# A change to a kernel

A Trainium2 kernel in raw Bass for eight cores. Each change is traced through the code before it is run; then its result is given, and at the end why.

## The inputs

From the reference program:

~~~python
D_MODEL = 1024
BATCH = 4
SEQ = 8192
DEPTH = 1
MLA_HEADS = 8
MLA_Q_LORA = 256
MLA_KV_LORA = 128
MLA_NOPE = 64
MLA_ROPE = 32
MLA_V = 64
SWA_HEADS = 8
SWA_KV_HEADS = 2
SWA_HEAD_DIM = 64
WINDOW = 128
BLOCK = 128
REL_BUCKETS = 32
REL_MAX_DIST = 128
ROPE_THETA = 10000.0
EPS = 1e-6
MLA_WIDTH = MLA_HEADS * MLA_V
SWA_WIDTH = SWA_HEADS * SWA_HEAD_DIM
MIX_WIDTH = MLA_WIDTH + SWA_WIDTH
IN_SPLITS = (MLA_Q_LORA, MLA_KV_LORA, MLA_ROPE,
             SWA_HEADS * SWA_HEAD_DIM, SWA_KV_HEADS * SWA_HEAD_DIM, SWA_KV_HEADS * SWA_HEAD_DIM,
             MIX_WIDTH)
IN_WIDTH = sum(IN_SPLITS)
def setup_inputs(seed: int = 0) -> dict:
    key = jax.random.key(seed)
    ks = jax.random.split(key, 16)
    f32 = jnp.float32
    x = jax.random.normal(ks[0], (BATCH, SEQ, D_MODEL), f32)
    offset = jax.random.randint(ks[1], (BATCH, 1), 0, 1024, dtype=jnp.int32)
    positions = (offset + jnp.arange(SEQ, dtype=jnp.int32)[None, :]).astype(jnp.int32)
    norm_gain = 1.0 + 0.05 * jax.random.normal(ks[2], (DEPTH, D_MODEL), f32)
    w_in = jax.random.normal(ks[3], (DEPTH, D_MODEL, IN_WIDTH), f32) * D_MODEL ** -0.5
    q_a_norm = 1.0 + 0.05 * jax.random.normal(ks[4], (DEPTH, MLA_Q_LORA), f32)
    w_q_b = jax.random.normal(ks[5], (DEPTH, MLA_Q_LORA, MLA_HEADS * (MLA_NOPE + MLA_ROPE)), f32) * MLA_Q_LORA ** -0.5
    kv_a_norm = 1.0 + 0.05 * jax.random.normal(ks[6], (DEPTH, MLA_KV_LORA), f32)
    w_kv_b = jax.random.normal(ks[7], (DEPTH, MLA_KV_LORA, MLA_HEADS * (MLA_NOPE + MLA_V)), f32) * MLA_KV_LORA ** -0.5
    sinks = jax.random.normal(ks[8], (DEPTH, SWA_HEADS), f32)
    rel_bias = 0.5 * jax.random.normal(ks[9], (REL_BUCKETS, SWA_HEADS), f32)
    w_out = jax.random.normal(ks[10], (DEPTH, MIX_WIDTH, D_MODEL), f32) * MIX_WIDTH ** -0.5
    final_norm = 1.0 + 0.05 * jax.random.normal(ks[11], (D_MODEL,), f32)
    return {"x": x, "positions": positions, "norm_gain": norm_gain, "w_in": w_in,
            "q_a_norm": q_a_norm, "w_q_b": w_q_b, "kv_a_norm": kv_a_norm, "w_kv_b": w_kv_b,
            "sinks": sinks, "rel_bias": rel_bias, "w_out": w_out, "final_norm": final_norm}
~~~

## The kernel

This version passes the check below. Parts that the changes do not touch are left out, as marked.

~~~python
import math
from contextlib import ExitStack
import numpy as np
import concourse.bass as bass
import concourse.mybir as mybir
from concourse.bass_utils import run_bass_kernel_spmd
F32 = mybir.dt.float32
BF16 = mybir.dt.bfloat16
I32 = mybir.dt.int32
AF = mybir.ActivationFunctionType
ALU = mybir.AluOpType
D_MODEL = 1024
NKC = 8
IN_WIDTH = 2208
EPS = 1e-6
NEG = -30000.0
SBUF_BASE = 17408
SBUF_END = 229376
TWO_PI = 2.0 * math.pi
C1 = 6.28125
C2 = TWO_PI - C1
class Eng:
    def __init__(self, e):
        self.e = e
        self.passed = {}
    def wait_ge(self, sem, v):
        if v > self.passed.get(sem.name, 0):
            self.passed[sem.name] = v
            self.e.wait_ge(sem, v)
def t5_thresholds():
    n = np.arange(0, 512)
    nf = np.maximum(n, 1).astype(np.float32)
    large = 16 + (np.log(nf / np.float32(16)) / np.float32(math.log(128 / 16)) * np.float32(16)).astype(np.int32)
    large = np.minimum(large, 31)
    b = np.where(n < 16, n, large)
    return [int(np.min(n[b >= k])) for k in range(1, 32)]
def step_plan(NSL):
    NT = 2 * NSL
    out = []
    seq = [0]
    def put(t, *entry):
        seq[0] += 1
        out.append((t, seq[0], entry))
# ... lines 44 to 50 left out
    for j in range(NSL + 1):
# ... lines 52 to 84 left out
        L = sum(g[2] for g in groups)
        acc = base0
# ... lines 87 to 121 left out
RELEASE = {"ss": "rs", "kv": "kvn", "gate": "sg", "pv": "y"}
# ... lines 123 to 127 left out
    for pos, en in enumerate(plan):
        if en[0] in GROUPS:
# ... lines 130 to 143 left out
GROUPS = ("ss", "kv", "kr", "ks", "vs", "kvss", "ql", "qss", "qs", "qh", "gate", "sc", "pv", "eb")
def build(S):
    NSL = S // 1024
    NT = 2 * NSL
    TO = NSL * 512
    NB = max(1, NT // 4)
    SCALE = float((64 + 32) ** -0.5)
    nc = bass.Bass("TRN2", target_bir_lowering=False)
    def din(name, shape, dt=F32):
        return nc.dram_tensor(name, list(shape), dt, kind="ExternalInput").ap()
# ... lines 154 to 172 left out
    out_d = nc.dram_tensor("out", [TO, D_MODEL], F32, kind="ExternalOutput").ap()
    q_dram = nc.dram_tensor("q_spill", [NSL, 128, 8, 512], BF16, kind="Internal").ap()
    g_dram = nc.dram_tensor("g_spill", [NSL, 128, 8, 512], BF16, kind="Internal").ap()
    kr_dram = nc.dram_tensor("kr_spill", [32, S], BF16, kind="Internal").ap()
    tab_dram = nc.dram_tensor("tab_spill", [NT, 64, 512], F32, kind="Internal").ap()
    uid = [0]
    def SB(name, shape, dt, off):
        assert off % 32 == 0, (name, off)
        nb = int(np.prod(shape[1:])) * (2 if dt == BF16 else 4)
        assert SBUF_BASE <= off and off + nb <= SBUF_END, (name, off, nb)
        uid[0] += 1
        return nc.alloc_sbuf_tensor_at("%s_%d" % (name, uid[0]), list(shape), dt, offset=off)
    class Arena:
        def __init__(self, start, end):
            self.p = start
            self.end = end
        def get(self, name, shape, dt):
            nb = int(np.prod(shape[1:])) * (2 if dt == BF16 else 4)
            nb = (nb + 31) // 32 * 32
            t = SB(name, shape, dt, self.p)
            self.p += nb
            assert self.p <= self.end, (name, self.p, self.end)
            return t
    with ExitStack() as st:
        PSX = [st.enter_context(nc.psum_tensor("psx%d" % i, [128, 1024], F32)) for i in range(4)]
        def bank(i):
            return PSX[i // 2][:, (i % 2) * 512:(i % 2) * 512 + 512]
        def sem(name):
            return st.enter_context(nc.semaphore(name))
        ca = Arena(SBUF_BASE, SBUF_END)
        CONSTS = ca.get("consts", [128, 8], F32)
        G1 = ca.get("g1", [128, 8], F32)
        GQ = ca.get("gq", [128, 2], F32)
        GQS = ca.get("gqs", [128, 2], F32)
        GK = ca.get("gk", [128, 1], F32)
        EPSC = ca.get("eps", [128, 1], F32)
        PIH = ca.get("pih", [128, 1], F32)
        ONEC = ca.get("onec", [128, 1], F32)
        ESK = ca.get("esk", [128, 8], F32)
        VALID = ca.get("valid", [128, 1], F32)
        SS4 = ca.get("ss4", [128, 2, 4], F32)
        ONES = ca.get("ones", [128, 128], BF16)
        TRI = ca.get("tri", [128, 128], BF16)
        WKV = ca.get("wkv", [128, 1024], BF16)
        KVN = ca.get("kvn", [128, S], BF16)
        A0 = ca.p
        XT = [ca.get("xt%d" % i, [128, 8, 512], F32) for i in range(2)]
        HX = ca.get("hx", [128, 8, 512], BF16)
        SQ = ca.get("sq", [128, 8, 512], BF16)
        QST = ca.get("qst", [128, 8, 512], BF16)
        WA = ca.get("wa", [128, 8, 448], BF16)
        W2 = ca.get("w2", [128, 8, 256], BF16)
        WQ = ca.get("wq", [128, 2, 1024], BF16)
# ... lines 226 to 228 left out
        HO = [ca.get("ho%d" % i, [128, 8, 512], BF16) for i in range(2)]
        sg_off = ca.p
        SG = [ca.get("sg%d" % i, [128, 8, 512], BF16) for i in range(2)]
        IND = [SB("ind%d" % i, [96, 32, 128], BF16, sg_off + i * 8192) for i in range(2)]
        QS = [ca.get("qs%d" % i, [128, 4, 512], BF16) for i in range(2)]
        KS = [ca.get("ks%d" % i, [128, 1024], BF16) for i in range(2)]
        VS = [ca.get("vs%d" % i, [128, 8, 3, 64], BF16) for i in range(2)]
        EB = ca.get("eb", [128, 2, 8, 128], F32)
        tmp_off = ca.p
        PX = [ca.get("px%d" % i, [128, 512], F32) for i in range(2)]
        PS = [ca.get("ps%d" % i, [128, 512], BF16) for i in range(4)]
        RCS = ca.get("rcs", [128, 512], F32)
        GT = [ca.get("gt%d" % i, [128, 512], F32) for i in range(2)]
        YS = ca.get("ys", [128, 4, 128], BF16)
        RS = ca.get("rs", [128, 512], F32)
        TABO = ca.get("tabo", [128, 512], F32)
        TABX = ca.get("tabx", [128, 512], F32)
# ... lines 246 to 248 left out
        QN = ca.get("qn", [128, 2, 512], BF16)
        KRS = [ca.get("krs%d" % i, [32, 512], BF16) for i in range(2)]
        ta = Arena(tmp_off, ca.p)
        POSF = ta.get("posf", [128, 512], F32)
        ANG = ta.get("ang", [128, 512], F32)
        KI = ta.get("ki", [128, 512], I32)
        KF = ta.get("kf", [128, 512], F32)
        COS = ta.get("cos", [128, 512], F32)
        SIN = ta.get("sin", [128, 512], F32)
        POSI = SB("posi", [128, NB, 512], I32, sg_off - 8192)
        ea = Arena(ca.p, SBUF_END)
        pb_off = ea.p
        PB = ea.get("pb", [96, 256], I32)
        PBF = ea.get("pbf", [96, 256], F32)
        PQT = ea.get("pqt", [96, 128], F32)
        RBA = ea.get("rba", [96, 8], F32)
        RBB = ea.get("rbb", [96, 8], F32)
        RHI = ea.get("rhi", [96, 8], BF16)
        RMI = ea.get("rmi", [96, 8], BF16)
        RLO = ea.get("rlo", [96, 8], BF16)
        D96 = ea.get("d96", [96, 8], BF16)
        TI = ea.get("ti", [128, 128], I32)
        TF = ea.get("tf", [128, 128], F32)
        TM = [SB("tm%d" % t, [128, 128], F32, pb_off + t * 512) for t in range(2)]
        pa = Arena(A0, B0)
        KT = [pa.get("kt%d" % i, [128, S], BF16) for i in range(2)]
        VP = pa.get("vp", [128, S // 128, 3, 64], BF16)
        PT = [pa.get("pt%d" % i, [128, 2, 512], BF16) for i in range(3)]
        QR = [pa.get("qr%d" % i, [128, 2, 512], BF16) for i in range(4)]
        pb = Arena(B0, SBUF_END)
        YT = pb.get("yt", [128, 4, TO], BF16)
        WO = pb.get("wo", [128, 8, 1024], BF16)
        G = [pb.get("g%d" % i, [128, 8, 512], BF16) for i in range(2)]
        XO = [pb.get("xo%d" % i, [128, 1024], F32) for i in range(2)]
        RR = [pb.get("rr%d" % i, [128, 1024], F32) for i in range(2)]
        OB = [pb.get("ob%d" % i, [128, 1024], F32) for i in range(2)]
        FG = pb.get("fg", [128, D_MODEL], F32)
        JNK = pb.get("jnk", [128, 1024], BF16)
        RC = pb.get("rc", [128, 512], F32)
        s_cin = sem("const_loaded")
        s_const = sem("pool_const_made")
# ... lines 290 to 333 left out
        s_exp = sem("probs_made")
        s_msk = sem("probs_masked")
        s_pv = sem("pv_done")
        s_yn = sem("y_norm_step")
        s_ff = sem("filler_in_psum")
        s_fr = sem("filler_read")
        s_op = sem("out_proj_in_psum")
        s_rr = sem("residual_added")
        s_gy = sem("mla_y_gated")
        s_oss = sem("out_norm_step")
        s_ob = sem("out_block_made")
        s_out = [sem("out%d_stored" % i) for i in range(2)]
        block = st.enter_context(nc.Block())
        plan = step_plan(NSL)
        gi = {}
        for en in plan:
            if en[0] in GROUPS:
                gi[en] = len(gi)
        NG = len(gi)
# ... lines 353 to 357 left out
        for en in plan:
# ... lines 359 to 362 left out
        def bank_of(*en):
            return bank(where[en][0])
        def filled(*en):
            return gi[en] + 1
        def free_sem(*en):
            return s_free[where[en][0]]
        def freed(*en):
            return where[en][1] + 1
        slots = [(p, j, hh, s) for p in range(4) for j in range(NSL) for hh in range(2) for s in range(4 * j + 4)]
        sidx = {sl: k for k, sl in enumerate(slots)}
        NS = len(slots)
        def slot_blocks(k):
            p, j, hh, s = slots[k]
            if s < 4 * j:
                return [(2 * s, 0), (2 * s + 1, 0)], False
            g = s - 4 * j
            return [(8 * j + g, 128 * g), (8 * j + 4 + g, 128 * g)], True
        masked_before = [0]
        for k in range(NS):
            masked_before.append(masked_before[-1] + (1 if slot_blocks(k)[1] else 0))
        fill = {k: [] for k in range(-1, NS + 1)}
        for c in range(NSL):
            for p in range(4):
                ent = [("kn", p, 2 * c), ("v", p, 2 * c), ("kn", p, 2 * c + 1), ("v", p, 2 * c + 1)]
                for n, en in enumerate(ent):
                    if c == 0:
                        k = -1 if p == 0 else sidx[(p - 1, NSL - 1, 1, 6 + 2 * n)]
                    else:
                        first = sidx[(p, c - 1, 0, 0)]
                        k = first + (2 * n + 1) * 8 * c // 8
                    fill[k].append(en)
        NPC = 32 * (NSL - 1)
        cur = sidx[(3, 1, 0, 0)] + 6.0
        pace = (NS - 2 - cur) / NPC
        gy_at, on_at, ob_at = {}, {}, {}
        last_piece = {}
        for j in range(NSL - 1):
            for n in range(32):
                cur = max(cur, sidx[(3, j, 1, 4 * j + 3)] + 7.0)
                k = int(cur)
                i, hf, pc = n // 8, n // 4 % 2, n % 4
                if n == 0:
                    gy_at[k - 3] = j
                fill[k].append(("op", j, i, hf, pc))
                if n % 8 == 7:
                    last_piece[4 * j + i] = k
                    on_at.setdefault(min(k + 1, NS), []).append(4 * j + i)
                    ob_at.setdefault(min(k + 3, NS), []).append(4 * j + i)
                cur += pace
        for n in range(32):
            fill[NS].append(("op", NSL - 1, n // 8, n // 4 % 2, n % 4))
        ff, of = {}, {}
        for k in range(-1, NS + 1):
            for en in fill[k]:
                if en[0] != "op":
                    ff[en] = len(ff)
                elif en[:4] not in of:
                    of[en[:4]] = len(of)
        def op_bank(en):
            if en[1] < NSL - 1:
                return 6
            return (6, 7, 0, 1, 2, 3)[(2 * en[2] + en[3]) % 6]
        def built(p, kb):
            return max(ff[("kn", p, kb // 4)], ff[("v", p, kb // 4)]) + 1
        def op_read(b, hf):
            return of[("op", b // 4, b % 4, hf)] + 1
        NOB = 4 * NSL
        def sync_prog(e):
# ... lines 431 to 443 left out
            def store_tables(b):
                q.wait_ge(s_sin, 2 * b + 2)
                for g in range(4):
                    e.dma_start(out=tab_dram[4 * b + g, 0:32, :], in_=COS[32 * g:32 * g + 32, :]).then_inc(s_tabst[b], 16)
                    e.dma_start(out=tab_dram[4 * b + g, 32:64, :], in_=SIN[32 * g:32 * g + 32, :]).then_inc(s_tabst[b], 16)
            def load_table(n):
                q.wait_ge(s_tabst[n // 4], 128)
                if n % 2 == 0:
                    if n >= 2:
                        q.wait_ge(free_sem("qh", n // 2 - 1, 7), freed("qh", n // 2 - 1, 7))
                        q.wait_ge(free_sem("kr", n - 2), freed("kr", n - 2))
                    e.dma_start(out=TABO[64:128, :], in_=tab_dram[n]).then_inc(s_tabo, 16)
                else:
                    if n >= 2:
                        q.wait_ge(free_sem("kr", n - 2), freed("kr", n - 2))
                    e.dma_start(out=TABX[64:128, :], in_=tab_dram[n]).then_inc(s_tabx, 16)
# ... lines 460 to 462 left out
            for en in plan:
# ... lines 464 to 482 left out
                elif k == "y" and en[2] == 3 and en[3] == 1:
# ... lines 484 to 487 left out
                    if j == NSL - 2:
                        q.wait_ge(s_h, 8 * NT)
                        for i in range(2):
                            q.wait_ge(s_krd[i], 16 * NSL)
# ... lines 492 to 496 left out
                        q.wait_ge(s_fill, filled("qh", NSL - 1, 7))
                        q.wait_ge(s_fill, filled("ks", NT - 1))
                        q.wait_ge(s_fill, filled("vs", NT - 1))
                        for m in range(min(4, NSL)):
                            e.dma_start(out=QR[m][:], in_=q_dram[m, :, 0:2, :]).then_inc(s_ql[m], 16)
# ... lines 502 to 505 left out
            for i in range(2):
                q.wait_ge(s_gd[i], 16 * (NSL // 2))
            e.dma_start(out=FG[:], in_=fg_in.partition_broadcast(128)).then_inc(s_fgl, 16)
            events = []
            for m in range(min(4, NSL), 4 * NSL):
                pm, jm = (m - 4) // NSL, (m - 4) % NSL
                events.append((sidx[(pm, jm, 1, 4 * jm + 3)], 0, "q", m))
            for j in range(NSL):
                events.append((-1 if j < 2 else last_piece[4 * (j - 2) + 3], 1, "g", j))
            for b in range(NOB):
                events.append((-1 if b < 2 else last_piece.get(b - 2, NS) + 0.5 + 0.1 * (b - 2 if b - 2 >= NOB - 4 else 0), 2, "x", b))
                at = [k for k in ob_at if b in ob_at[k]]
                events.append((at[0] if at else NS + 0.55 + 0.1 * b, 3, "o", b))
            events.sort()
            for (_, _, kind, n) in events:
                if kind == "q":
                    pn, jn = n // NSL, n % NSL
                    pm, jm = (n - 4) // NSL, (n - 4) % NSL
                    q.wait_ge(s_qk, sidx[(pm, jm, 1, 4 * jm + 3)] + 1)
                    e.dma_start(out=QR[n % 4][:], in_=q_dram[jn, :, 2 * pn:2 * pn + 2, :]).then_inc(s_ql[n % 4], 16)
                elif kind == "g":
                    if n >= 2:
                        q.wait_ge(s_op, op_read(4 * (n - 2) + 3, 1))
                    e.dma_start(out=G[n % 2][:], in_=g_dram[n]).then_inc(s_gl[n % 2], 16)
                elif kind == "x":
                    if n >= 2:
                        q.wait_ge(s_rr, op_read(n - 2, 1))
                    e.dma_start(out=XO[n % 2][:], in_=x_own[n * 128:(n + 1) * 128, :]).then_inc(s_xo[n % 2], 16)
                else:
                    q.wait_ge(s_ob, n + 1)
                    e.dma_start(out=out_d[n * 128:(n + 1) * 128, :], in_=OB[n % 2][:]).then_inc(s_out[n % 2], 16)
            for k in range(2):
                q.wait_ge(s_out[k], 16 * NOB // 2)
        def pe_prog(e):
            q = Eng(e)
            q.wait_ge(s_const, 1)
            def proj(en, n, W, lo, H):
                for kc in range(NKC):
                    q.wait_ge(s_h, hidx[("h", n, kc)] + 1)
                    m = e.matmul(bank_of(*en), lhsT=W[:, kc, lo:lo + 128], rhs=H[:, kc, :], start=(kc == 0), stop=(kc == NKC - 1))
                return m
            for en in plan:
# ... lines 548 to 551 left out
                if k in ("kv", "kr", "ks", "vs"):
                    n = en[1]
                    H = HO[n // 2 % 2] if n % 2 == 0 else HX
# ... lines 555 to 618 left out
            def filler(en):
                if en[0] != "op":
                    b = bank(6 + ff[en] % 2) if en[1] < 3 else bank(7)
                    q.wait_ge(s_fr, ff[en] - (1 if en[1] < 3 else 0))
                if en[0] == "kn":
                    p, t = en[1], en[2]
# ... lines 625 to 633 left out
                else:
                    j, i, hf, pc = en[1:]
                    q.wait_ge(s_gy, j + 1)
                    q.wait_ge(s_wo, 16)
                    b = bank(op_bank(en))
                    if j < NSL - 1:
                        q.wait_ge(s_rr, of[en[:4]])
                        q.wait_ge(s_fr, ff[("v", 2, NT - 1)] + 1)
                    else:
                        q.wait_ge(s_exp, NS)
                        q.wait_ge(s_fr, len(ff))
                        q.wait_ge(s_rr, of[en[:4]] - (5 if 2 * i + hf >= 6 else 2 * i + hf))
                    for kc in (2 * pc, 2 * pc + 1):
                        m = e.matmul(b, lhsT=G[j % 2][:, kc, i * 128:(i + 1) * 128], rhs=WO[:, kc, hf * 512:(hf + 1) * 512],
                                     start=(kc == 0), stop=(kc == NKC - 1))
                    if pc == 3:
                        m.then_inc(s_op, 1)
            def scores(k):
                p, j, hh, s = slots[k]
                m_ = NSL * p + j
                if k >= 2:
                    q.wait_ge(s_exp, k - 1)
                q.wait_ge(s_ql[m_ % 4], 16 * (m_ // 4 + 1))
                q.wait_ge(s_krl[0 if j == 0 else 1], 64)
                blocks, diag = slot_blocks(k)
                for t, (kb, c0) in enumerate(blocks):
                    q.wait_ge(s_fr, built(p, kb))
                    m = e.matmul(PSX[k % 2][:, t * 512:t * 512 + 512 - c0], lhsT=KT[hh][:, kb * 128:(kb + 1) * 128], rhs=QR[m_ % 4][:, hh, c0:512],
                                 start=True, stop=True)
# ... lines 663 to 667 left out
            for k in range(NS):
                p, j, hh, s = slots[k]
                if k + 2 < NS:
                    scores(k + 2)
                a = (NSL * p + j) * 2 + hh
                blocks, diag = slot_blocks(k)
                acc = bank(4 + a % 2)
                if s == 0 and a >= 2:
                    q.wait_ge(s_yn, 2 * (a - 1))
                q.wait_ge(s_vp1, 2)
                for n, t in enumerate((1, 0)):
                    kb, c0 = blocks[t]
                    q.wait_ge(s_exp, k + 1)
                    if diag and t == 0:
                        q.wait_ge(s_msk, masked_before[k] + 1)
                    m = e.matmul(acc[:, c0:512], lhsT=VP[:, kb, hh:hh + 2, :], rhs=PT[k % 3][:, t, 0:512 - c0], start=(s == 0 and n == 0),
                                 stop=(s == 4 * j + 3 and n == 1))
                m.then_inc(s_pv, 1)
                for en in fill[k]:
                    filler(en)
            for en in fill[NS]:
                filler(en)
        def act_prog(e):
            q = Eng(e)
            def sins(b):
                q.wait_ge(s_rope, 13 * b + 12)
                if b >= 1:
                    q.wait_ge(s_tabst[b - 1], 128)
                e.activation(out=SIN[:], in_=ANG[:], func=AF.Sin, scale=CONSTS[:, 1:2]).then_inc(s_sin, 1)
                q.wait_ge(s_rope, 13 * b + 13)
                e.activation(out=COS[:], in_=KF[:], func=AF.Sin, scale=-1.0, bias=PIH[:, 0:1]).then_inc(s_sin, 1)
            q.wait_ge(s_cin, 16 * 13)
            q.wait_ge(s_const, 1)
            sins(0)
            e.activation(out=ESK[:], in_=ESK[:], func=AF.Exp).then_inc(s_esk, 1)
            e.activation(out=GQS[:], in_=GQ[:], func=AF.Copy, scale=SCALE).then_inc(s_gqs, 1)
            for en in plan:
                k = en[0]
                if k == "sq":
                    n, i = en[1], en[2]
                    q.wait_ge(s_x[n % 2], 16 * (n // 2 + 1))
                    if n >= 1:
                        q.wait_ge(s_fill, filled("ss", n - 1))
                    e.activation(out=SQ[:, 2 * i:2 * i + 2, :], in_=XT[n % 2][:, 2 * i:2 * i + 2, :], func=AF.Square).then_inc(s_sq, 1)
                elif k == "rs":
                    n = en[1]
                    q.wait_ge(s_fill, filled("ss", n))
                    if n >= 1:
                        q.wait_ge(s_h, 8 * n)
                    e.activation(out=RS[:], in_=bank_of("ss", n), func=AF.Ln, bias=EPSC[:, 0:1], scale=1.0 / D_MODEL).then_inc(free_sem("ss", n), 1)
                    q.wait_ge(free_sem("ss", n), freed("ss", n))
                    e.activation(out=RS[:], in_=RS[:], func=AF.Exp, scale=-0.5).then_inc(s_rs, 1)
                elif k == "rope":
                    sins(en[1])
# ... lines 722 to 729 left out
                elif k in ("kvss", "qss"):
# ... lines 731 to 737 left out
                    q.wait_ge(free_sem(*en), freed(*en))
                    e.activation(out=RS2[:], in_=RS2[:], func=AF.Exp, scale=-0.5).then_inc(s_rs2, 1)
                elif k == "qs":
                    j, u = en[1], en[2]
                    q.wait_ge(s_fill, filled(*en))
                    if j >= 2:
                        q.wait_ge(s_fill, filled("sc", j - 2, 3, 1, 1))
                    e.activation(out=QS[j % 2][:, u, :], in_=bank_of(*en), func=AF.Copy, scale=0.125).then_inc(free_sem(*en), 1)
                elif k == "gate":
                    j, gt = en[1], en[2]
# ... lines 748 to 755 left out
                    T = GT[c % 2]
                    e.activation(out=T[:], in_=bank_of(*en), func=AF.Exp, scale=-1.0).then_inc(s_gact, 1)
                    q.wait_ge(s_gact, 3 * c + 1)
                    e.activation(out=T[:], in_=T[:], func=AF.Ln, bias=ONEC[:, 0:1]).then_inc(s_gact, 1)
                    q.wait_ge(s_gact, 3 * c + 2)
                    e.activation(out=T[:], in_=T[:], func=AF.Exp, scale=-1.0).then_inc(s_gact, 1)
                elif k == "sc":
                    j, i, g, t = en[1:]
# ... lines 764 to 767 left out
                    else:
                        for b in range(NB):
                            q.wait_ge(s_tabst[b], 128)
                    e.activation(out=PX[c % 2][:], in_=bank_of(*en), func=AF.Exp).then_inc(free_sem(*en), 1)
                elif k == "yr":
                    j, i, g = en[1:]
                    c = 8 * j + 2 * i + g
                    r = slice(64, 128) if g == 0 else slice(0, 64)
                    q.wait_ge(s_srow, c + 1)
                    e.activation(out=RCS[r, :], in_=RCS[r, :], func=AF.Ln).then_inc(s_srln, 1)
                    q.wait_ge(s_srln, c + 1)
                    e.activation(out=RCS[r, :], in_=RCS[r, :], func=AF.Exp, scale=-1.0).then_inc(s_srec, 1)
                elif k == "eb":
                    b = en[1]
                    t, q0 = b // 4, (b % 4) * 32
                    q.wait_ge(s_fill, filled(*en))
                    e.activation(out=EB[:, t, :, q0:q0 + 32].rearrange("p h q -> p q h"), in_=bank_of(*en)[:, 0:256].rearrange("p (q h) -> p q h", h=8),
                                 func=AF.Exp).then_inc(free_sem(*en), 1)
            def out_norm(b):
                q.wait_ge(s_rr, op_read(b, 1))
                r = b % 2
                if b >= 2:
                    q.wait_ge(s_ob, b - 1)
                if b >= 1:
                    q.wait_ge(s_oss, 3 * b)
                e.activation(out=JNK[:], in_=RR[r][:], func=AF.Square, accum_out=SS4[:, r, 0:1]).then_inc(s_oss, 1)
                q.wait_ge(s_oss, 3 * b + 1)
                e.activation(out=SS4[:, r, 1:2], in_=SS4[:, r, 0:1], func=AF.Ln, bias=EPSC[:, 0:1], scale=1.0 / D_MODEL).then_inc(s_oss, 1)
                q.wait_ge(s_oss, 3 * b + 2)
                e.activation(out=SS4[:, r, 2:3], in_=SS4[:, r, 1:2], func=AF.Exp, scale=-0.5).then_inc(s_oss, 1)
            q.wait_ge(s_fill, max(filled("qh", NSL - 1, 7), filled("vs", NT - 1), filled("ql", NSL - 1, 1)))
            for k in range(NS):
                p, j, hh, s = slots[k]
                blocks, diag = slot_blocks(k)
                w = 512 - blocks[0][1]
                q.wait_ge(s_qk, k + 1)
                if k >= 3:
                    q.wait_ge(s_pv, k - 2)
                e.activation(out=PT[k % 3][:, :, 0:w], in_=PSX[k % 2][:].rearrange("p (a b) -> p a b", a=2)[:, :, 0:w], func=AF.Exp).then_inc(s_exp, 1)
                for b in on_at.get(k, []):
                    out_norm(b)
            for b in on_at.get(NS, []):
                out_norm(b)
            for i in range(4):
                out_norm(NOB - 4 + i)
        def dve_prog(e):
            q = Eng(e)
            def rope(b):
                n = 13 * b
                if b == 0:
                    q.wait_ge(s_posi, 64 * NB)
                    q.wait_ge(s_cin, 16 * 13)
                else:
                    q.wait_ge(s_sin, 2 * b)
                e.tensor_copy(out=POSF[:], in_=POSI[:, b, :]).then_inc(s_rope, 1)
                q.wait_ge(s_rope, n + 1)
                e.tensor_scalar(out=ANG[:], in0=POSF[:], scalar1=CONSTS[:, 0:1], scalar2=None, op0=ALU.mult).then_inc(s_rope, 1)
                q.wait_ge(s_rope, n + 2)
                e.tensor_scalar(out=KI[:], in0=ANG[:], scalar1=1.0 / TWO_PI, scalar2=None, op0=ALU.mult).then_inc(s_rope, 1)
                q.wait_ge(s_rope, n + 3)
                e.tensor_copy(out=KF[:], in_=KI[:]).then_inc(s_rope, 1)
                q.wait_ge(s_rope, n + 4)
                e.scalar_tensor_tensor(out=ANG[:], in0=KF[:], scalar=-C1, in1=ANG[:], op0=ALU.mult, op1=ALU.add).then_inc(s_rope, 1)
                q.wait_ge(s_rope, n + 5)
                e.scalar_tensor_tensor(out=ANG[:], in0=KF[:], scalar=-C2, in1=ANG[:], op0=ALU.mult, op1=ALU.add).then_inc(s_rope, 1)
                q.wait_ge(s_rope, n + 6)
                e.tensor_scalar(out=KF[:], in0=ANG[:], scalar1=math.pi, scalar2=-TWO_PI, op0=ALU.is_gt, op1=ALU.mult).then_inc(s_rope, 1)
                q.wait_ge(s_rope, n + 7)
                e.tensor_tensor(out=ANG[:], in0=ANG[:], in1=KF[:], op=ALU.add).then_inc(s_rope, 1)
                q.wait_ge(s_rope, n + 8)
                e.tensor_scalar(out=KF[:], in0=ANG[:], scalar1=-math.pi, scalar2=TWO_PI, op0=ALU.is_lt, op1=ALU.mult).then_inc(s_rope, 1)
                q.wait_ge(s_rope, n + 9)
                e.tensor_tensor(out=ANG[:], in0=ANG[:], in1=KF[:], op=ALU.add).then_inc(s_rope, 1)
                q.wait_ge(s_rope, n + 10)
                e.tensor_scalar(out=ANG[:], in0=ANG[:], scalar1=3.14159, scalar2=-3.14159, op0=ALU.min, op1=ALU.max).then_inc(s_rope, 1)
                q.wait_ge(s_rope, n + 11)
                e.tensor_scalar(out=KF[:], in0=ANG[:], scalar1=-1.0, scalar2=None, op0=ALU.mult).then_inc(s_rope, 1)
                q.wait_ge(s_rope, n + 12)
                e.tensor_tensor(out=KF[:], in0=KF[:], in1=ANG[:], op=ALU.max).then_inc(s_rope, 1)
            rope(0)
            e.memset(TABO[0:64, :], 1.0)
            for en in plan:
                k = en[0]
                if k == "h":
# ... lines 852 to 854 left out
                    if n % 2 == 0:
                        H = HO[n // 2 % 2]
# ... lines 857 to 859 left out
                    else:
                        H = HX
# ... lines 862 to 867 left out
                elif k == "kr":
                    n = en[1]
                    q.wait_ge(s_fill, filled(*en))
                    if n % 2 == 0:
                        T = TABO
                        q.wait_ge(s_tabo, 16 * (n // 2 + 1))
                    else:
                        T = TABX
# ... lines 876 to 951 left out
                elif k == "y":
# ... lines 953 to 960 left out
                    e.tensor_tensor(out=YS[ro, :, :], in0=bank_of(*pe_)[ro, :].rearrange("p (a b) -> p a b", a=4),
                                    in1=RCS[r, :].rearrange("p (a b) -> p a b", a=4), op=ALU.mult).then_inc(free_sem(*pe_), 1)
                    if g == 1:
                        for gg in range(2):
# ... lines 965 to 967 left out
                        y = SG[j % 2][:, 4:8, i * 128:(i + 1) * 128]
                        e.tensor_tensor(out=y, in0=y, in1=YS[:], op=ALU.mult).then_inc(s_yg, 1)
            q.wait_ge(s_fill, NG)
            for i in range(2):
                q.wait_ge(s_gd[i], 16 * (NSL // 2))
            q.wait_ge(s_qd, 16 * NSL)
            q.wait_ge(s_h, 8 * NT)
            def read_filler(en):
                if en[0] != "op":
                    f = ff[en]
                    b = bank(6 + f % 2) if en[1] < 3 else bank(7)
                if en[0] == "kn":
                    t = en[2]
                    q.wait_ge(s_ff, f + 1)
                    e.tensor_copy(out=KT[0][0:64, t * 512:(t + 1) * 512], in_=b[0:64, :])
                    e.tensor_copy(out=KT[1][0:64, t * 512:(t + 1) * 512], in_=b[64:128, :]).then_inc(s_fr, 1)
                elif en[0] == "v":
                    t = en[2]
                    q.wait_ge(s_ff, f + 1)
                    e.tensor_copy(out=VP[:, 4 * t:4 * t + 4, 0::2, :], in_=b.rearrange("p (w g d) -> p w g d", w=4, g=2)).then_inc(s_fr, 1)
                else:
                    j, i, hf, pc = en[1:]
                    if pc < 3:
                        return
                    ob = 4 * j + i
                    q.wait_ge(s_xo[ob % 2], 16 * (ob // 2 + 1))
                    q.wait_ge(s_op, of[en[:4]] + 1)
                    if ob >= 2:
                        q.wait_ge(s_ob, ob - 1)
                    e.tensor_tensor(out=RR[ob % 2][:, hf * 512:(hf + 1) * 512], in0=bank(op_bank(en)), in1=XO[ob % 2][:, hf * 512:(hf + 1) * 512],
                                    op=ALU.add).then_inc(s_rr, 1)
            def out_block(b):
                q.wait_ge(s_oss, 3 * b + 3)
                q.wait_ge(s_fgl, 16)
                if b >= 2:
                    q.wait_ge(s_out[b % 2], 16 * (b // 2))
                e.scalar_tensor_tensor(out=OB[b % 2][:], in0=RR[b % 2][:], scalar=SS4[:, b % 2, 2:3], in1=FG[:], op0=ALU.mult, op1=ALU.mult).then_inc(s_ob, 1)
            def gate_y(j):
                q.wait_ge(s_gl[j % 2], 16 * (j // 2 + 1))
                q.wait_ge(s_yn, 2 * ((NSL * 3 + j) * 2 + 2))
                e.tensor_tensor(out=G[j % 2][:, 0:4, :], in0=G[j % 2][:, 0:4, :], in1=YT[:, :, j * 512:(j + 1) * 512], op=ALU.mult).then_inc(s_gy, 1)
            for en in fill[-1]:
                read_filler(en)
            for k in range(NS):
                p, j, hh, s = slots[k]
                a = (NSL * p + j) * 2 + hh
                diag = slot_blocks(k)[1]
                if diag:
                    q.wait_ge(s_exp, k + 1)
                    e.tensor_tensor(out=PT[k % 3][:, 0, 0:128], in0=PT[k % 3][:, 0, 0:128], in1=TRI[:], op=ALU.mult).then_inc(s_msk, 1)
                if k in gy_at:
                    gate_y(gy_at[k])
                for en in fill[k]:
                    read_filler(en)
                for b in ob_at.get(k, []):
                    out_block(b)
                if s == 4 * j + 3:
                    acc = bank(4 + a % 2)
                    vr = slice(64 * hh, 64 * hh + 64)
                    sr = slice(64 - 64 * hh, 128 - 64 * hh)
                    q.wait_ge(s_pv, k + 1)
                    q.wait_ge(s_yn, 2 * a)
                    e.reciprocal(out=RC[sr, :], in_=acc[sr, :]).then_inc(s_yn, 1)
                    q.wait_ge(s_yn, 2 * a + 1)
                    e.tensor_tensor(out=YT[vr, p, j * 512:(j + 1) * 512], in0=acc[vr, :], in1=RC[sr, :], op=ALU.mult).then_inc(s_yn, 1)
            for b in ob_at.get(NS, []):
                out_block(b)
            gate_y(NSL - 1)
            for n, en in enumerate(fill[NS]):
                read_filler(en)
                if n % 8 == 7 and n >= 15:
                    out_block(NOB - 4 + n // 8 - 1)
            out_block(NOB - 1)
        def pool_prog(e):
            q = Eng(e)
            e.dma_start(out=WA[:].rearrange("p k c -> p (k c)"), in_=wa_in).then_inc(s_wa, 16)
            e.memset(EPSC[:], EPS)
            e.memset(PIH[:], math.pi / 2)
# ... lines 1046 to 1086 left out
            q.wait_ge(s_const, 14)
            e.tensor_scalar(out=TRI[:], in0=TF[:], scalar1=0.0, scalar2=None, op0=ALU.is_ge).then_inc(s_const, 1)
            e.tensor_scalar(out=TM[0][:], in0=TF[:], scalar1=0.0, scalar2=None, op0=ALU.is_lt).then_inc(s_const, 1)
            e.tensor_scalar(out=TM[1][:], in0=TF[:], scalar1=0.0, scalar2=None, op0=ALU.is_ge).then_inc(s_const, 1)
            q.wait_ge(s_const, 17)
            for t in range(2):
                for b in range(4 * t, 4 * t + 4):
                    q.wait_ge(free_sem("eb", b), freed("eb", b))
                e.tensor_tensor(out=EB[:, t, :, :], in0=EB[:, t, :, :], in1=TM[t][:].unsqueeze(1).to_broadcast([128, 8, 128]), op=ALU.mult).then_inc(s_ebm, 1)
            q.wait_ge(s_ebm, 2)
            for b in range(NB):
                q.wait_ge(s_tabst[b], 128)
            for en in plan:
                if en[0] == "sc":
# ... lines 1101 to 1106 left out
                    e.tensor_tensor(out=PS[c % 4][:], in0=PX[c % 2][:], in1=EB[:, t, 4 * g:4 * g + 4, :].rearrange("p a b -> p (a b)"),
                                    op=ALU.mult).then_inc(s_pp, 1)
            q.wait_ge(s_qd, 16 * NSL)
            q.wait_ge(s_fill, max(filled("vs", NT - 1), filled("ks", NT - 1), filled("ss", NT - 1)))
            e.memset(VP[:, :, 1, :], 1.0).then_inc(s_vp1, 1)
            q.wait_ge(s_vp1, 1)
            e.tensor_scalar(out=VP[:, 4, 1, :], in0=ONES[:, 0:64], scalar1=VALID[:, 0:1], scalar2=None, op0=ALU.mult).then_inc(s_vp1, 1)
            q.wait_ge(s_fill, NG)
            for i in range(2):
                q.wait_ge(s_gd[i], 16 * (NSL // 2))
            for b in range(8):
                q.wait_ge(s_free[b], uses[b])
            e.dma_start(out=WO[:].rearrange("p k c -> p (k c)"), in_=wo_in).then_inc(s_wo, 16)
        block.tensor(pe_prog)
        block.scalar(act_prog)
        block.vector(dve_prog)
        block.gpsimd(pool_prog)
        block.sync(sync_prog)
    return nc
def token_blocks(j, p):
    own = [8 * j + 2 * i + p for i in range(4)]
    oth = [8 * j + 2 * i - 1 + p for i in range(4)]
    return own + oth
def prep_inputs(inputs, B, S):
    NSL = S // 1024
    NT = S // 512
# ... lines 1133 to 1135 left out
    def kmajor(w):
        k = w.shape[0] // 128
        return np.ascontiguousarray(w.reshape(k, 128, w.shape[1]).transpose(1, 0, 2).reshape(128, k * w.shape[1]))
# ... lines 1139 to 1169 left out
    consts[0:96, 2] = np.tile(thr, 3)
# ... lines 1171 to 1193 left out
def assemble(results, B, S):
    NSL = S // 1024
    out = np.zeros((B, S, D_MODEL), np.float32)
    for c in range(2 * B):
        b, p = c // 2, c % 2
        oc = np.asarray(results[c]["out"])
        for j in range(NSL):
            for i in range(4):
                blk = 8 * j + 2 * i + p
                r = j * 512 + i * 128
                out[b, blk * 128:(blk + 1) * 128] = oc[r:r + 128]
    return out
def run(inputs, B, S):
    nc = build(S)
    in_maps = prep_inputs(inputs, B, S)
    res = run_bass_kernel_spmd(nc, in_maps, core_ids=list(range(2 * B)))
    return assemble(res.results, B, S)
def kernel(**inputs):
    return run(inputs, 4, 8192)
~~~

## The check

Each version is built for the chip and then run in the instruction-level simulator with its race detector on. The run must end, and the outputs must be finite and agree with the reference within bounds. A version can fail by a data race, a semaphore race, a deadlock, NaN or inf, wrong values, a read of memory that it has not written, or a refusal by the build. The simulator fills memory that was never written with NaN and refuses most reads of bytes that still belong to an earlier tile.

## Change 1, to the kernel above

~~~diff
--- before.py
+++ after.py
@@ -210,7 +210,7 @@
         ONEC = ca.get("onec", [128, 1], F32)
         ESK = ca.get("esk", [128, 8], F32)
         VALID = ca.get("valid", [128, 1], F32)
-        SS4 = ca.get("ss4", [128, 2, 4], F32)
+        SS4 = ca.get("ss4", [128, 2, 3, 2], F32)
         ONES = ca.get("ones", [128, 128], BF16)
         TRI = ca.get("tri", [128, 128], BF16)
         WKV = ca.get("wkv", [128, 1024], BF16)
@@ -280,7 +280,7 @@
         WO = pb.get("wo", [128, 8, 1024], BF16)
         G = [pb.get("g%d" % i, [128, 8, 512], BF16) for i in range(2)]
         XO = [pb.get("xo%d" % i, [128, 1024], F32) for i in range(2)]
-        RR = [pb.get("rr%d" % i, [128, 1024], F32) for i in range(2)]
+        RR = [pb.get("rr%d" % i, [128, 1024], F32) for i in range(4)]
         OB = [pb.get("ob%d" % i, [128, 1024], F32) for i in range(2)]
         FG = pb.get("fg", [128, D_MODEL], F32)
         JNK = pb.get("jnk", [128, 1024], BF16)
@@ -340,6 +340,7 @@
         s_op = sem("out_proj_in_psum")
         s_rr = sem("residual_added")
         s_gy = sem("mla_y_gated")
+        s_osq = sem("out_sum_sq_made")
         s_oss = sem("out_norm_step")
         s_ob = sem("out_block_made")
         s_out = [sem("out%d_stored" % i) for i in range(2)]
@@ -385,7 +386,11 @@
             for p in range(4):
                 ent = [("kn", p, 2 * c), ("v", p, 2 * c), ("kn", p, 2 * c + 1), ("v", p, 2 * c + 1)]
                 for n, en in enumerate(ent):
-                    if c == 0:
+                    if p == 3 and c <= NSL - 3:
+                        k = sidx[(2, NSL - 1, 1, 6 + 4 * c + n)]
+                    elif p == 3:
+                        k = sidx[(3, 0, 0, 0)] + 4 * (c - NSL + 2) + n
+                    elif c == 0:
                         k = -1 if p == 0 else sidx[(p - 1, NSL - 1, 1, 6 + 2 * n)]
                     else:
                         first = sidx[(p, c - 1, 0, 0)]
@@ -406,8 +411,9 @@
                 fill[k].append(("op", j, i, hf, pc))
                 if n % 8 == 7:
                     last_piece[4 * j + i] = k
-                    on_at.setdefault(min(k + 1, NS), []).append(4 * j + i)
-                    ob_at.setdefault(min(k + 3, NS), []).append(4 * j + i)
+                    if i % 2 == 1:
+                        on_at.setdefault(min(k + 2, NS), []).append(2 * j + i // 2)
+                        ob_at.setdefault(min(k + 4, NS), []).extend([4 * j + i - 1, 4 * j + i])
                 cur += pace
         for n in range(32):
             fill[NS].append(("op", NSL - 1, n // 8, n // 4 % 2, n % 4))
@@ -420,7 +426,7 @@
                     of[en[:4]] = len(of)
         def op_bank(en):
             if en[1] < NSL - 1:
-                return 6
+                return 6 + en[3]
             return (6, 7, 0, 1, 2, 3)[(2 * en[2] + en[3]) % 6]
         def built(p, kb):
             return max(ff[("kn", p, kb // 4)], ff[("v", p, kb // 4)]) + 1
@@ -513,9 +519,9 @@
             for j in range(NSL):
                 events.append((-1 if j < 2 else last_piece[4 * (j - 2) + 3], 1, "g", j))
             for b in range(NOB):
-                events.append((-1 if b < 2 else last_piece.get(b - 2, NS) + 0.5 + 0.1 * (b - 2 if b - 2 >= NOB - 4 else 0), 2, "x", b))
+                events.append((-1 if b < 2 else last_piece.get(b - 2, NS) + 0.5 + 0.001 * b, 2, "x", b))
                 at = [k for k in ob_at if b in ob_at[k]]
-                events.append((at[0] if at else NS + 0.55 + 0.1 * b, 3, "o", b))
+                events.append((at[0] if at else NS + 0.7 + 0.001 * b, 3, "o", b))
             events.sort()
             for (_, _, kind, n) in events:
                 if kind == "q":
@@ -637,12 +643,12 @@
                     q.wait_ge(s_wo, 16)
                     b = bank(op_bank(en))
                     if j < NSL - 1:
-                        q.wait_ge(s_rr, of[en[:4]])
-                        q.wait_ge(s_fr, ff[("v", 2, NT - 1)] + 1)
+                        q.wait_ge(s_rr, of[en[:4]] - 1)
+                        q.wait_ge(s_fr, len(ff))
                     else:
                         q.wait_ge(s_exp, NS)
                         q.wait_ge(s_fr, len(ff))
-                        q.wait_ge(s_rr, of[en[:4]] - (5 if 2 * i + hf >= 6 else 2 * i + hf))
+                        q.wait_ge(s_rr, of[en[:4]] - (5 if 2 * i + hf >= 6 else max(2 * i + hf, 1)))
                     for kc in (2 * pc, 2 * pc + 1):
                         m = e.matmul(b, lhsT=G[j % 2][:, kc, i * 128:(i + 1) * 128], rhs=WO[:, kc, hf * 512:(hf + 1) * 512],
                                      start=(kc == 0), stop=(kc == NKC - 1))
@@ -673,7 +679,7 @@
                 blocks, diag = slot_blocks(k)
                 acc = bank(4 + a % 2)
                 if s == 0 and a >= 2:
-                    q.wait_ge(s_yn, 2 * (a - 1))
+                    q.wait_ge(s_yn, 4 * (a - 1))
                 q.wait_ge(s_vp1, 2)
                 for n, t in enumerate((1, 0)):
                     kb, c0 = blocks[t]
@@ -783,18 +789,14 @@
                     q.wait_ge(s_fill, filled(*en))
                     e.activation(out=EB[:, t, :, q0:q0 + 32].rearrange("p h q -> p q h"), in_=bank_of(*en)[:, 0:256].rearrange("p (q h) -> p q h", h=8),
                                  func=AF.Exp).then_inc(free_sem(*en), 1)
-            def out_norm(b):
-                q.wait_ge(s_rr, op_read(b, 1))
-                r = b % 2
-                if b >= 2:
-                    q.wait_ge(s_ob, b - 1)
-                if b >= 1:
-                    q.wait_ge(s_oss, 3 * b)
-                e.activation(out=JNK[:], in_=RR[r][:], func=AF.Square, accum_out=SS4[:, r, 0:1]).then_inc(s_oss, 1)
-                q.wait_ge(s_oss, 3 * b + 1)
-                e.activation(out=SS4[:, r, 1:2], in_=SS4[:, r, 0:1], func=AF.Ln, bias=EPSC[:, 0:1], scale=1.0 / D_MODEL).then_inc(s_oss, 1)
-                q.wait_ge(s_oss, 3 * b + 2)
-                e.activation(out=SS4[:, r, 2:3], in_=SS4[:, r, 1:2], func=AF.Exp, scale=-0.5).then_inc(s_oss, 1)
+            def out_norm(m):
+                r = m % 2
+                q.wait_ge(s_osq, 2 * m + 2)
+                if m >= 2:
+                    q.wait_ge(s_ob, 2 * m - 2)
+                e.activation(out=SS4[:, r, 1, :], in_=SS4[:, r, 0, :], func=AF.Ln, bias=EPSC[:, 0:1], scale=1.0 / D_MODEL).then_inc(s_oss, 1)
+                q.wait_ge(s_oss, 2 * m + 1)
+                e.activation(out=SS4[:, r, 2, :], in_=SS4[:, r, 1, :], func=AF.Exp, scale=-0.5).then_inc(s_oss, 1)
             q.wait_ge(s_fill, max(filled("qh", NSL - 1, 7), filled("vs", NT - 1), filled("ql", NSL - 1, 1)))
             for k in range(NS):
                 p, j, hh, s = slots[k]
@@ -808,8 +810,8 @@
                     out_norm(b)
             for b in on_at.get(NS, []):
                 out_norm(b)
-            for i in range(4):
-                out_norm(NOB - 4 + i)
+            for i in range(2):
+                out_norm(NOB // 2 - 2 + i)
         def dve_prog(e):
             q = Eng(e)
             def rope(b):
@@ -992,29 +994,45 @@
                     ob = 4 * j + i
                     q.wait_ge(s_xo[ob % 2], 16 * (ob // 2 + 1))
                     q.wait_ge(s_op, of[en[:4]] + 1)
-                    if ob >= 2:
-                        q.wait_ge(s_ob, ob - 1)
-                    e.tensor_tensor(out=RR[ob % 2][:, hf * 512:(hf + 1) * 512], in0=bank(op_bank(en)), in1=XO[ob % 2][:, hf * 512:(hf + 1) * 512],
+                    if ob >= 4:
+                        q.wait_ge(s_ob, ob - 3)
+                    R = RR[ob % 4]
+                    e.tensor_tensor(out=R[:, hf * 512:(hf + 1) * 512], in0=bank(op_bank(en)), in1=XO[ob % 2][:, hf * 512:(hf + 1) * 512],
                                     op=ALU.add).then_inc(s_rr, 1)
+                    if hf == 1:
+                        q.wait_ge(s_rr, of[en[:4]] + 1)
+                        if ob >= 1:
+                            q.wait_ge(s_osq, ob)
+                        if ob >= 4:
+                            q.wait_ge(s_oss, 2 * (ob // 2 - 2) + 2)
+                        e.scalar_tensor_tensor(out=JNK[:], in0=R[:], scalar=1.0, in1=R[:], op0=ALU.mult, op1=ALU.mult,
+                                               accum_out=SS4[:, ob // 2 % 2, 0, ob % 2:ob % 2 + 1]).then_inc(s_osq, 1)
             def out_block(b):
-                q.wait_ge(s_oss, 3 * b + 3)
+                q.wait_ge(s_oss, 2 * (b // 2) + 2)
                 q.wait_ge(s_fgl, 16)
                 if b >= 2:
                     q.wait_ge(s_out[b % 2], 16 * (b // 2))
-                e.scalar_tensor_tensor(out=OB[b % 2][:], in0=RR[b % 2][:], scalar=SS4[:, b % 2, 2:3], in1=FG[:], op0=ALU.mult, op1=ALU.mult).then_inc(s_ob, 1)
+                e.scalar_tensor_tensor(out=OB[b % 2][:], in0=RR[b % 4][:], scalar=SS4[:, b // 2 % 2, 2, b % 2:b % 2 + 1], in1=FG[:], op0=ALU.mult, op1=ALU.mult).then_inc(s_ob, 1)
             def gate_y(j):
                 q.wait_ge(s_gl[j % 2], 16 * (j // 2 + 1))
-                q.wait_ge(s_yn, 2 * ((NSL * 3 + j) * 2 + 2))
+                q.wait_ge(s_yn, 4 * ((NSL * 3 + j) * 2 + 2))
                 e.tensor_tensor(out=G[j % 2][:, 0:4, :], in0=G[j % 2][:, 0:4, :], in1=YT[:, :, j * 512:(j + 1) * 512], op=ALU.mult).then_inc(s_gy, 1)
+            def norm_half(k, n):
+                p, j, hh, s = slots[k]
+                a = (NSL * p + j) * 2 + hh
+                acc = bank(4 + a % 2)
+                vr = slice(64 * hh, 64 * hh + 64)
+                sr = slice(64 - 64 * hh, 128 - 64 * hh)
+                cl = slice(256 * n, 256 * n + 256)
+                q.wait_ge(s_pv, k + 1)
+                q.wait_ge(s_yn, 4 * a + 2 * n)
+                e.reciprocal(out=RC[sr, cl], in_=acc[sr, cl]).then_inc(s_yn, 1)
+                q.wait_ge(s_yn, 4 * a + 2 * n + 1)
+                e.tensor_tensor(out=YT[vr, p, j * 512 + 256 * n:j * 512 + 256 * n + 256], in0=acc[vr, cl], in1=RC[sr, cl], op=ALU.mult).then_inc(s_yn, 1)
             for en in fill[-1]:
                 read_filler(en)
             for k in range(NS):
                 p, j, hh, s = slots[k]
-                a = (NSL * p + j) * 2 + hh
-                diag = slot_blocks(k)[1]
-                if diag:
-                    q.wait_ge(s_exp, k + 1)
-                    e.tensor_tensor(out=PT[k % 3][:, 0, 0:128], in0=PT[k % 3][:, 0, 0:128], in1=TRI[:], op=ALU.mult).then_inc(s_msk, 1)
                 if k in gy_at:
                     gate_y(gy_at[k])
                 for en in fill[k]:
@@ -1022,21 +1040,19 @@
                 for b in ob_at.get(k, []):
                     out_block(b)
                 if s == 4 * j + 3:
-                    acc = bank(4 + a % 2)
-                    vr = slice(64 * hh, 64 * hh + 64)
-                    sr = slice(64 - 64 * hh, 128 - 64 * hh)
-                    q.wait_ge(s_pv, k + 1)
-                    q.wait_ge(s_yn, 2 * a)
-                    e.reciprocal(out=RC[sr, :], in_=acc[sr, :]).then_inc(s_yn, 1)
-                    q.wait_ge(s_yn, 2 * a + 1)
-                    e.tensor_tensor(out=YT[vr, p, j * 512:(j + 1) * 512], in0=acc[vr, :], in1=RC[sr, :], op=ALU.mult).then_inc(s_yn, 1)
+                    norm_half(k, 0)
+                if k >= 1 and slots[k - 1][3] == 4 * slots[k - 1][1] + 3:
+                    norm_half(k - 1, 1)
+            norm_half(NS - 1, 1)
             for b in ob_at.get(NS, []):
                 out_block(b)
             gate_y(NSL - 1)
             for n, en in enumerate(fill[NS]):
                 read_filler(en)
-                if n % 8 == 7 and n >= 15:
-                    out_block(NOB - 4 + n // 8 - 1)
+                if n == 23:
+                    out_block(NOB - 4)
+                    out_block(NOB - 3)
+            out_block(NOB - 2)
             out_block(NOB - 1)
         def pool_prog(e):
             q = Eng(e)
@@ -1117,6 +1133,10 @@
             for b in range(8):
                 q.wait_ge(s_free[b], uses[b])
             e.dma_start(out=WO[:].rearrange("p k c -> p (k c)"), in_=wo_in).then_inc(s_wo, 16)
+            for k in range(NS):
+                if slot_blocks(k)[1]:
+                    q.wait_ge(s_exp, k + 1)
+                    e.tensor_tensor(out=PT[k % 3][:, 0, 0:128], in0=PT[k % 3][:, 0, 0:128], in1=TRI[:], op=ALU.mult).then_inc(s_msk, 1)
         block.tensor(pe_prog)
         block.scalar(act_prog)
         block.vector(dve_prog)
~~~

### Trace

1. Hunks in order.
- SS4 goes from [128,2,4] to [128,2,3,2]; RR from 2 to 4 tiles; a new semaphore s_osq.
- The p = 3 fillers get new slots. on_at now holds pairs m and ob_at holds two blocks, at k+2 and k+4.
- op_bank gives 6 + hf for j < NSL-1. The sync keys for "x" and "o" change.
- In the op filler the s_rr and s_fr waits change. The PE s_yn wait becomes 4*(a-1).
- out_norm keeps only Ln and Exp, on pairs. The DVE makes the squares into JNK and SS4.
- The acc normalisation is split into norm_half. The diagonal mask moves from DVE to Pool. The DVE tail is reordered.

2. Space. SS4 takes 48 bytes, padded to 64, so A0 and everything after it in ca move by 32. A0 = 17408 + 10*32 + 64 + 256 + 256 + 2048 + 16384 = 36736. KT, VP, PT and QR take 32768 + 24576 + 6144 + 8192 = 71680, so pa ends at 108416. XT through WQ take 72704, to 109440. The pb arena is now 32768 + 16384 + 16384 + 8192 + 16384 + 8192 + 4096 + 2048 + 2048 = 106496, which stays within the kernel's `SBUF_END` if B0 is at most 122880. B0 is set in lines left out (226 to 228); at 109440 pb would end at 215936. No printed line makes it overflow.

3. Aliasing. OB, FG, JNK and RC move up 8192 bytes over stage-one buffers. With B0 near 109440, FG lands on YS, RS and TABO. Does the FG DMA start too early? Sync first waits `s_h, 8 * NT`, then s_gd, which follows the last gated y; its earlier q stores sit before that in its queue, though their waits are left out. RR's new extent covers EB and PX, which Pool reads. The first RR write waits s_op, whose matmul waits s_wo, a DMA issued by Pool after its s_free waits. RC's first write waits s_pv. These close on the printed waits.

4. Filler slots for p = 3, NSL = 8. For c = 0..5 the slot is (2,7,1,6+4c+n), so s runs from 6 to 29 of 32. With c = 0, n = 0 the filler follows PV of s = 6 and scores of s = 8. It rewrites KT blocks 0..3, last read at s = 0 and 1. In general blocks 8c..8c+3 are last used at s = 4c+1 and rewritten from s = 6+4c; blocks 8c+4..8c+7 are last used at 4c+3 and rewritten from 8+4c. Diagonal blocks are 56..63, while c <= 5 reaches only 47. KT[0] is idle in hh = 1. DVE waits `s_ff, f + 1`, and the Trainium skill's TensorEngine page says matmuls complete in program order. For c = 6, 7 the slots are 864..871, after all p = 2 reads.

5. First use for p = 3. Scores of slot 864 are issued at PE slot 862, i.e. s = 30, and need blocks 0 and 4, built at s = 6..9. j = 6 needs up to block 55, built by 867. No wait points forward. These fillers use bank 7 alone with `s_fr >= ff`, so each follows the previous read.

6. Op banks. NS = 1152 and the first op is at 872 + 6 = 878, after the last filler at 871. The `s_fr >= len(ff)` wait can be met, and it protects bank 7. Op of-2 is the prior user of the same bank and `of - 1` demands its read. In the tail with F = 56: idx 0 (bank 6) waits 55, so op 54 is read; idx 1 (bank 7) waits 56, op 55 read; idx 2..5 wait 56 plus s_exp = NS; idx 6 waits 57 and idx 7 waits 58, the reads of idx 0 and 1. All match.

7. norm_half. For a, half 0 waits 4a and brings s_yn to 4a+2; half 1 waits 4a+2 and brings it to 4a+4. PE starting a waits 4(a-1), exactly a-2 complete. Half 1 runs in DVE iteration k+1, while the next group uses the other bank and lasts at least 4 slots. gate_y(j) needs 4*((24+j)*2+2), all of a = 49+2j; its slot is at least 4 after the last slot. The final half precedes gate_y(7). RC halves are disjoint in columns and all steps are chained by s_yn.

8. The mask on Pool. It waits s_exp k+1, writes PT[k % 3][:, 0, 0:128] and increments s_msk once per diagonal slot in slot order; PE waits `masked_before[k] + 1` before t = 0. The t = 1 matmul reads another plane. ACT overwrites at k+3 after s_pv k+1. TRI was made by Pool before s_const 17 was awaited. All operands are bf16 in SBUF, so no PSUM rule applies. Did DVE lose needed order with its s_exp wait? Its KT and VP writes have s_ff, its acc reads s_pv, its op reads s_op.

9. Squares. For hf = 1, `s_rr >= of + 1` covers both halves of R. JNK is ordered by `s_osq >= ob`. SS4 row 0 of pair m is rewritten after s_oss 2(m-2)+2, when Ln and Exp of m-2 are done. RR[ob % 4] waits s_ob ob-3, i.e. block ob-4 stored into OB; that block also waited for Exp, hence for its square. SS4 is F32. The Trainium skill describes instructions that write out an accumulator. That scalar_tensor_tensor takes accum_out and sums is not shown in the printed code; this remains a risk.

10. out_norm(m). s_osq 2m+2 means both squares. s_ob 2m-2 means blocks up to 2m-3 have read row 2 of the same r. Exp waits s_oss 2m+1. The old 3*b wait is gone: can Ln(m) overtake Exp(m-1)? They touch different r, and ScalarE is a strict FIFO per the Trainium skill; s_exp increments already stand on one queue in this way. The counts remain unambiguous.

11. Cycles. The pace is (1150 - 878)/224 = 1.214. Blocks 0 and 1 finish at 878 + 15*1.214 = 896; ACT norms at 898, DVE out_blocks at 900. ACT at 898 waits only for DVE iteration 896, whose PE slot needs exp 898 at most, already issued. Block 4's first read is near 920, wanting s_ob 1, met at 900. The last non-tail op is at 1148: norm at 1150, blocks 26 and 27 at NS. The tail m = 14 needs s_ob 26, m = 15 needs 28; both precede. DVE reads 28, 29, 30, emits 28 and 29, reads 31, emits 30 and 31; reading 31 needs s_ob 28.

12. Sync. Tail order is o26, o27 (1152), x30, x31 (1152.53), then o28..o31 (1152.73). x30 waits the read of block 28, x31 that of 29, both before DVE needs them. out_block(30) needs store 28, whose o event waits s_ob 29, already given at n == 23. The q events end at key 943, well before slot 1088.

13. No fault was found. The riskiest new access is the early rewrite of KT and VP in the middle of (2,7,1), closed by `s_ff, f + 1` with at least four slots of margin. Unprinted B0 and the accum_out form are what remains. The forecast is that the change passes.

Verdict before the run: it passes the check (chance of passing: 83 in 100).

### Result

The version passed the check.

## Why change 1 passed

A near version deadlocked:

~~~text
DeadlockException: Deadlock detected!
simulate(): machine quiescent with 5 timeline(s) still parked — deadlock:
  Core 0: DVE waits for SP, SP waits for DVE.
  Core 0: DVE is stuck at I-18185 (EventSemaphore, just before kernel.py:1000): xo1_loaded (Sem162) is 240 and must be >= 256. SP I-19782 (DMACopy, kernel.py:539) would add 16, but comes 3 instructions after I-19779, where SP is stuck.
  Core 0: SP is stuck at I-19779 (EventSemaphore, just before kernel.py:542): out_block_made (Sem176) is 28 and must be >= 29. DVE I-18196 (TensorScalarPtr, kernel.py:1015) would add 1, but comes 11 instructions after I-18185, where DVE is stuck; 3 more instructions would add to it.
[cut]
~~~

From that version to this one:

~~~diff
--- before.py
+++ after.py
@@ -520,7 +520,7 @@
                 events.append((-1 if j < 2 else last_piece[4 * (j - 2) + 3], 1, "g", j))
             for b in range(NOB):
-                events.append((-1 if b < 2 else last_piece.get(b - 2, NS) + 0.5 + 0.1 * (b - 2 if b - 2 >= NOB - 4 else 0), 2, "x", b))
+                events.append((-1 if b < 2 else last_piece.get(b - 2, NS) + 0.5 + 0.001 * b, 2, "x", b))
                 at = [k for k in ob_at if b in ob_at[k]]
-                events.append((at[0] if at else NS + 0.55 + 0.1 * b, 3, "o", b))
+                events.append((at[0] if at else NS + 0.7 + 0.001 * b, 3, "o", b))
             events.sort()
             for (_, _, kind, n) in events:
@@ -1050,5 +1050,5 @@
             for n, en in enumerate(fill[NS]):
                 read_filler(en)
-                if n == 31:
+                if n == 23:
                     out_block(NOB - 4)
                     out_block(NOB - 3)
~~~

The tail is where the near version stopped: DVE, before reading block 31, waits `s_xo[ob % 2], 16 * (ob // 2 + 1)` = 256, and SP's load of `XO` for 31 is queued among stores that wait for DVE.

In the near version the x keys for 30 and 31 are NS + 3.3 and NS + 3.4, and the o keys for 28 and 29 are NS + 3.35 and NS + 3.45. SP therefore runs x30, o28, x31, o29. o28 waits for s_ob 29, and with `if n == 31:` DVE makes block 28 only after reading 31. The message shows this pair: xo1_loaded 240 of 256, out_block_made 28 of 29.

Here the x keys are NS + 0.53 and NS + 0.531, before the stores from NS + 0.728. x30 and x31 wait only for the reads of blocks 28 and 29. `if n == 23:` also makes 28 and 29 before the read of 31. By the printed waits either edit alone removes this cycle; neither was run alone.

The deciding rule comes from the code and the message: a queue stops at its first unmet wait, so a load behind a store cannot feed the work that the store awaits.

On a chip. No chip run of this version is shown, and a pass in the simulator leaves that open.

The trace in hindsight. The forecast was right. Steps 11 and 12 decided it: x30 and x31 precede o28, and blocks 28 and 29 are emitted before 31 is read.

Step 3 rests on left-out lines for "FG lands on YS, RS and TABO" and "RR's new extent covers EB and PX". With B0 at 109440 the printed sizes put RR at 183168 to 199552 and FG at 207744. Both statements hold if the left-out lines place 24576 bytes between B0 and HO; neither would hold if HO started at B0. Step 2's fit likewise rests on the unseen B0.

The pass settles, for build and simulator, the open doubts on B0 and on scalar_tensor_tensor with accum_out.

To carry over. When the tail order of loads, stores and the compute between them changes, list the issuing queue's real order from its sort keys, and check that no load stands behind a store whose data the compute engine makes only after it needs that load.
